# A change to a kernel

A Trainium2 kernel in raw Bass. Each change is traced through the code before it is run; then its result is given, and at the end why.

## The inputs

From the reference program:

~~~python
D_MODEL = 1024
BATCH = 1
SEQ = 512
DEPTH = 2
N_MIXERS = 2
N_A_LAYERS = (DEPTH + 1) // 2
N_B_LAYERS = DEPTH // 2
DIL_CONFIGS = ((128, 1), (512, 4), (2048, 16))
N_GROUPS = len(DIL_CONFIGS)
A_HEADS = 8
A_HEAD_DIM = 128
A_WIDTH = A_HEADS * A_HEAD_DIM
A_QKV_COLS = 3 * N_GROUPS * A_WIDTH
B_HEADS = 8
Q_LORA = 256
KV_LORA = 128
NOPE_DIM = 128
ROPE_DIM = 64
V_DIM = 128
QK_DIM = NOPE_DIM + ROPE_DIM
B_IN_COLS = Q_LORA + KV_LORA + ROPE_DIM
D_FF = 4 * D_MODEL
ROPE_THETA = 10000.0
EPS = 1e-6
Q_BLOCK = 128
NEG_FILL = -1e30
DEPTH_2 = 1
D_MIX = D_MODEL
D_ATTN = D_MIX // 2
D_LRU = D_MIX - D_ATTN
HEAD_DIM = 64
V_DIM_2 = 2 * HEAD_DIM
N_ATTN_HEADS = D_ATTN // V_DIM_2
N_LRU_BLOCKS = 8
LRU_BLOCK = D_LRU // N_LRU_BLOCKS
CONV_WIDTH = 4
CONV_PAD = (CONV_WIDTH // 2, CONV_WIDTH - 1 - CONV_WIDTH // 2)
LRU_C = 8.0
MIX_IN = 3 * D_ATTN + 2 * D_LRU
D_FF_2 = ((8 * D_MODEL // 3 + 127) // 128) * 128
N_SUB = 3
_first_inputs = second_inputs
def setup_inputs(seed=0):
    out = dict(first_inputs(seed))
    for name, value in second_inputs(seed + 1).items():
        if name != "x":
            out[name + "_2"] = value
    return out
def setup_inputs(seed=0):
    import zlib
    import numpy as np
    out = dict(_drawn_inputs(seed))
    spreads = {}
    factors = {'norm_mix': 3.663,
     'a_q_gain': 8.0,
     'a_k_gain': 8.0,
     'b_q_a_gain': 8.0,
     'b_kv_a_gain': 4.324,
     'b_q_gain': 8.0,
     'b_k_gain': 8.0,
     'b_ada_2': 4.08,
     'norm_g_2': 4.033,
     'lru_lambda_2': 25.167,
     'conv_w_2': 5.209,
     'conv_b_2': 8.0,
     'lru_w_gate_2': 5.924,
     'lru_b_gate_2': 8.0}
    for name, (base, spread) in spreads.items():
        noise = np.random.default_rng([zlib.crc32(name.encode()), seed]).standard_normal(out[name].shape)
        drawn = base * np.exp(spread * noise) if base else spread * noise
        out[name] = __import__('jax').numpy.asarray(drawn.astype(out[name].dtype))
    for name, factor in factors.items():
        out[name] = (out[name] * factor).astype(out[name].dtype)
    return out
~~~

## The kernel

This version passes the check below. Parts that the changes do not touch are left out, as marked.

~~~python
from contextlib import ExitStack
import numpy as np
import concourse.bass as bass
from concourse import mybir
F32 = mybir.dt.float32
F32R = mybir.dt.float32r
I32 = mybir.dt.int32
ALU = mybir.AluOpType
ACT = mybir.ActivationFunctionType
AX = mybir.AxisListType
P = 128
T = 512
# ... lines 13 to 22 left out
FFN_CHUNKS = 4
HID = 22
HALF = HID // 2
ADA_TILES = 9
# ... lines 27 to 33 left out
FFN_UNITS = 16 + 8 * (FFN_CHUNKS - 1)
# ... lines 35 to 48 left out
SW = 2 * (FFN_CHUNKS - 1)
# ... lines 50 to 60 left out
PLANS = [plan(n) for n in PAIRS]
BLOCKS = [len(p) for p in PLANS]
BLOCK0 = [sum(BLOCKS[:g]) for g in GROUPS_OF_PAIRS]
# ... lines 64 to 70 left out
HI_ORDER = [sorted(range(BLOCKS[g]), key=lambda b: (hi_step(g, b), b)) for g in GROUPS_OF_PAIRS]
LO_ORDER = [sorted(range(BLOCKS[g]), key=lambda b: (lo_step(g, b), b)) for g in GROUPS_OF_PAIRS]
# ... lines 73 to 89 left out
def place(u):
    return u - R2 + sum(BLOCKS[g] // 2 for g in GROUPS_OF_PAIRS if unit_after(g) <= u)
# ... lines 92 to 99 left out
def half_slot(g, b):
    return (2 * place(unit_after(g)) - BLOCKS[g] + b) % 8
def half_slot_copies():
    seen, uses = [0] * 8, {}
    for g in GROUPS_OF_PAIRS:
        for b in range(BLOCKS[g]):
# ... lines 106 to 122 left out
def build(nc, stream, twin, x_in, cols_in, crow_in, lam_in, pos_in, ada_in, gate_in, rope_in, consts_in, mask_in, out, stop="all"):
    with ExitStack() as ctx:
# ... lines 125 to 179 left out
        f_c = [at(f"f_c{layer}", [P, 2, T], arena + (64, 100)[layer] * KB) for layer in range(2)]
# ... lines 181 to 302 left out
        def block_high(g, b):
            return after("Z_hi", BLOCK0[g] + HI_ORDER[g].index(b))
        def block_low(g, b):
            return after("Z_lo", BLOCK0[g] + LO_ORDER[g].index(b))
# ... lines 307 to 338 left out
            if ends_unit(e):
                return after("mm", {7: U_BK, 15: U_BV, 19: U_BQ, 23: U_BQ + 1, 27: U_BQ + 2}[e])
            return after("B_out", sum(not ends_unit(f) for f in range(e)))
        rq = small[:, 8:40]
        def sum_event(nn, last=True):
            return sum(8 if n in (5, 6) else 2 for n in range(nn + last)) - last
        def scaled(nn, k):
            return after("N_s", 8 * sum(n not in (1, 2, 3) for n in range(nn)) + k)
        def collected(kind, nn, k):
            return after(kind + "_ac", 6 * nn + k - 1)
        FFN_IN = ((h_hi, h_lo), (g_hi, g_lo))
        FFN_SUMS = ((x_hi, x_lo), (z_hi, z_lo))
        def relu_event(c, n):
            return after("F_r", 20 * (c // 4) + (4 + 4 * (c % 4) if c % 4 else 0) + n)
        def y_added(yy, k, step=1):
            return after("Y_x", 2 * (KT * yy + k) + step)
        LAST_ON_PE = 5
        def last_scaled(k):
            return after("Y_x", 4 * KT + (k if k < LAST_ON_PE else LAST_ON_PE + 2 * (k - LAST_ON_PE)))
        def last_added(k):
            return after("Y_sq", 3 * KT + k) if k < LAST_ON_PE else after("Y_x", 4 * KT + LAST_ON_PE + 2 * (k - LAST_ON_PE) + 1)
        def last_bank(k):
            return bank((0, 1, 2, 3, 6)[k])
        def b_evacuated(e):
            return after("B_ea" if e % 2 == 0 else "B_ed", e // 2)
        def sw_out(ph, half, o):
            if o == KT - 1:
                return after("mm", sw_first(2 * ph + half) + SW_UNITS[2 * ph + half] - 1)
            return after("Sw_out", (2 * ph + half) * (KT - 1) + o)
        @program.sync
        def _(sp):
            def load_unit(u, sl, back=3):
                sp.wait_ge(*after("lo", u - back))
                sp.dma_start(raw[:, sl, :], stream[bass.ds(u, 1)].rearrange("a p n -> (a p) n")) \
                  .then_inc(S[f"raw{sl}"], 16)
            def load_ada(c, sl):
                sp.wait_ge(*after("AD", c - 3))
                sp.dma_start(ada_raw[:, sl, :], ada_in[bass.ds(c, 1)].rearrange("a p n -> (a p) n")) \
                  .then_inc(S[f"ada{sl}"], 16)
            sp.dma_start(x[:, 0:4, :], x_in[:, 0:4, :]).then_inc(S["x_in0"], 16)
            sp.dma_start(cols[:], cols_in).then_inc(S["col_in"], 16)
            load_unit(0, 0)
            sp.dma_start(x[:, 4:8, :], x_in[:, 4:8, :]).then_inc(S["x_in1"], 16)
            load_unit(1, 1)
            sp.dma_start(ones[:], consts_in[0]).then_inc(S["par_in"], 16)
            sp.dma_start(small[0:64, 8:12], lam_in).then_inc(S["par_in"], 16)
            load_unit(2, 2)
            sp.dma_start(a_cos[:], rope_in[0]).then_inc(S["tab_in"], 16)
            sp.dma_start(a_sin[:], rope_in[1]).then_inc(S["tab_in"], 16)
            sp.dma_start(ident[:], consts_in[1]).then_inc(S["tab_in"], 16)
            sp.dma_start(rotm[:], consts_in[2]).then_inc(S["tab_in"], 16)
            sp.dma_start(a_mask[:], mask_in).then_inc(S["msk_in"], 16)
            with sp.Fori(1, A_UNITS // 3) as i:
                for j in range(3):
                    load_unit(i * 3 + j, j)
            for u in range(U_AO, U_F0):
                load_unit(u, slot(u), back=3 if u < U_AO + 4 else 4)
            def load_block(g, b):
                p = 2 * (PAIR0[g] + PLANS[g][b][1])
                row, part = COPIED[PLANS[g][b][0]]
                if b < 8:
                    sp.wait_ge(*after("lo", unit_after(g) - 4 + b // 2))
                else:
                    raw_read(sp, g, b - 8)
                sp.dma_start(block(raw, g, b), twin[p + row, :, part * T:(part + 1) * T]).then_inc(S[f"cp{half_slot(g, b)}"], 16)
            def load_blocks(g, first, end):
                for b in range(first, end):
                    if PLANS[g][b][0] in COPIED:
                        load_block(g, b)
            def load_after_blocks(g, i):
                u = unit_after(g) + i
                raw_read(sp, g, BLOCKS[g] - 8 + 2 * i)
                raw_read(sp, g, BLOCKS[g] - 7 + 2 * i)
                sp.dma_start(raw[:, slot(u), :], stream[u]).then_inc(S[f"raw{slot(u)}"], 16)
            def ffn_loads(layer):
                sp.wait_ge(*after(("A_oL", "B_oL")[layer], HEADS - 1))
                sp.dma_start(crow[:], crow_in).then_inc(S["crow_in"], 16)
                if layer == 0:
                    sp.dma_start(b_cos[:], rope_in[2]).then_inc(S["btab"], 16)
                    sp.dma_start(b_sin[:], rope_in[3]).then_inc(S["btab"], 16)
# ... lines 419 to 452 stand in the diff
            ffn_loads(1)
            def swiglu_loads(c, begun=0):
                for u in range(begun, SW_UP[c]):
                    load_unit(sw_first(c) + u, slot(sw_first(c) + u), back=4)
                load_blocks(SW + c, 0, BLOCKS[SW + c])
                for i in range(4):
                    load_after_blocks(SW + c, i)
                for u in range(SW_UP[c] + 4, SW_UNITS[c]):
                    load_unit(sw_first(c) + u, slot(sw_first(c) + u), back=4)
            swiglu_loads(0, begun=2)
            swiglu_loads(1)
            for u in range(U_MI, U_S2):
                load_unit(u, slot(u), back=4)
            swiglu_loads(2)
            swiglu_loads(3)
            for k in (0, 1, 2, 5, 3, 6, 4, 7):
                sp.wait_ge(*last_added(k))
                sp.dma_start(out[:, k, :], x[:, k, :]).then_inc(S["out_st"], 16)
            sp.wait_ge(S["out_st"], 16 * KT)
        @program.gpsimd
        def _(pool):
            credits(pool, "lo")
            def add_block(g, b):
                p = 2 * (PAIR0[g] + PLANS[g][b][1])
                row, part = ADDED[PLANS[g][b][0]]
                pool.wait_ge(*copied(g, b))
                if g or PLANS[g][b][1]:
                    pool.wait_ge(S["ad_" + PLANS[g][b][0]], 16 * (PAIR0[g] + PLANS[g][b][1]))
                pool.dma_start(block(raw, g, b), twin[p + row, :, part * T:(part + 1) * T], accum_op=ALU.add) \
                    .then_inc(S["ad_" + PLANS[g][b][0]], 16)
            for g in GROUPS_OF_PAIRS:
                for b in range(BLOCKS[g]):
                    if PLANS[g][b][0] in ADDED:
                        add_block(g, b)
        @program.tensor
        def _(pe):
            credits(pe, "mm", "A_T", "A_PV")
            def mm3(o, whi, wlo, xh, xl, start, stop, read=pairs):
                xh, xl = read(xh), read(xl)
                nc.tensor.matmul(o, whi, xh, start=start, stop=False)
                nc.tensor.matmul(o, whi, xl, start=False, stop=False)
                return nc.tensor.matmul(o, wlo, xh, start=False, stop=stop)
            def unit(u, sl, o, xh, xl, ready=None):
                pe.wait_ge(*after("lo", u))
                for k in range(KT):
                    if ready:
                        pe.wait_ge(*ready(k))
                    last = mm3(o, tile_of(w_hi, sl, k), tile_of(w_lo, sl, k), xh[:, k, :], xl[:, k, :], k == 0, k == KT - 1)
                last.then_inc(S["mm"], 1)
            def units_together(u, slots, outs, xh, xl, ready, turn=range(KT)):
                pe.wait_ge(*after("lo", u + len(slots) - 1))
                for k in turn:
                    pe.wait_ge(*ready(k))
                    for sl, o in zip(slots, outs):
                        last = mm3(o, tile_of(w_hi, sl, k), tile_of(w_lo, sl, k), xh[:, k, :], xl[:, k, :], k == turn[0], k == turn[-1])
                        if k == turn[-1]:
                            last.then_inc(S["mm"], 1)
            def square_sums(nn, k):
                pe.wait_ge(*after("N_sq", 8 * nn + k))
                nc.tensor.matmul(bank(7), ones[:], sq[:, k % 2, :], start=(k == 0), stop=(k == KT - 1)) \
                  .then_inc(S["N_ms"], 1)
            def collected_sums(kind, nn):
                collected_first(kind, nn)
                collected_last(kind, nn)
            def collected_first(kind, nn):
                pe.wait_ge(*collected(kind, nn, 6))
                nc.tensor.matmul(bank(7), ones[:], nrm[:, 0, :], start=True, stop=False).then_inc(S[kind + "_ms"], 1)
            def collected_last(kind, nn):
                pe.wait_ge(*after(kind + "_sq", 8 * nn + 7))
                nc.tensor.matmul(bank(7), ones[:], sq[:, 1, :], start=False, stop=True).then_inc(S[kind + "_ms"], 1)
            def idle(n, event=None):
                if event is not None:
                    pe.wait_ge(*event)
                for _ in range(n):
                    nc.tensor.matmul(bank(6, P), ident[:], ones[:], start=True, stop=True)
            def idle_before(nn):
                idle(5)
                idle(4, after("N_rst", nn))
                idle(3, after("N_hi", 8 * nn))
            def norm_ready(nn):
# ... lines 533 to 657 left out
            def ffn(layer):
# ... lines 659 to 680 left out
                for i in range(1, FFN_CHUNKS):
# ... lines 682 to 685 left out
            def ffn_chunk(layer, i):
# ... lines 687 to 689 left out
                n = BLOCKS[g]
# ... lines 691 to 696 left out
                for b in range(n - 1):
                    strassen_block(g, b, FFN_IN[layer], FFN_SUMS[layer], left, layer if i == 1 else None)
                pe.wait_ge(*after("lo", u0))
                pe.wait_ge(*after("F_s", 8 * c + 5))
                for k in range(KT):
                    if k == 2:
                        strassen_block(g, n - 1, FFN_IN[layer], FFN_SUMS[layer], left)
# ... lines 704 to 719 left out
            def swiglu(ph, half):
# ... lines 721 to 739 left out
                for b in range(BLOCKS[g] - 1):
                    strassen_block(g, b, (h_hi, h_lo), (x_hi, x_lo), left, 2 + ph if half == 0 else None)
                for d in range(KT):
# ... lines 743 to 749 left out
                    for k in range(HALF):
                        if d == 0 and k == 3:
                            strassen_block(g, BLOCKS[g] - 1, (h_hi, h_lo), (x_hi, x_lo), left)
# ... lines 753 to 1051 left out
            for n in range(2, 20):
# ... lines 1053 to 1055 left out
                for k in range(KT):
                    at_step = n * MIX + k
                    if at_step in GATES_AT:
                        m_gates(GATES_AT.index(at_step))
                    if at_step in ROPE_AT:
                        m_rotate(ROPE_AT.index(at_step))
                    if at_step in VALUE_AT:
                        m_turn(VALUE_AT.index(at_step))
                    if at_step in SUM_AT:
                        c_sum(SUM_AT.index(at_step))
                    if at_step in SOFT_AT:
                        m = SOFT_AT.index(at_step)
# ... lines 1068 to 1097 left out
        def _(act):
# ... lines 1099 to 1143 left out
            def a_head(h, par, project=True, attend=True, h0=0):
                more = (h - h0) * 3
                for j in range(9):
                    n = 9 * h + j
                    if project:
                        split(U_A + n + 2, U_A + 9 * h0 + j + 2, more)
                        act.wait_ge(*after("mm", U_A + n))
                        if j < 2:
                            act.wait_ge(*after("A_vt", 3 * h - 2 + j))
                        elif j == 6:
                            act.wait_ge(*after("A_vt", 3 * h - 3))
                        else:
                            act.wait_ge(*after("A_qn", 6 * h + min(j - 2, 5)))
                        if j == 6:
                            v = bank((par + j) % 2).rearrange("p (r i) -> p r i", r=RES)
                            A(a_vc[:, 64:T].rearrange("p (i r) -> p r i", r=RES), v[:, :, 0:112], ACT.Copy)
                            A(a_vc[:, 0:64].rearrange("p (i r) -> p r i", r=RES), v[:, :, 112:128], ACT.Copy).then_inc(S["A_evac"], 1)
                        else:
                            if j < 6:
                                q = 6 * h + j
                                act.wait_ge(*after("A_ms", q - 2))
                                A(stored(sq[:, j % 2, :]), by_parity(bank((par + j) % 2)), ACT.Square).then_inc(S["A_sq"], 1)
                            A(a_raw[:, (par + j) % 2, :], bank((par + j) % 2), ACT.Copy).then_inc(S["A_evac"], 1)
                        if j < 6:
                            act.wait_ge(*after("A_sq", q))
                            A(w_hi[:, 3, (j % 2) * T:(j % 2 + 1) * T], sq[:, j % 2, :], ACT.Copy).then_inc(S["A_sh"], 1)
                        if 1 <= j < 7:
                            q = 6 * h + j - 1
                            act.wait_ge(*after("A_ms", q))
                            act.wait_ge(*after("A_qn", q - 2))
                            inverse_root(bank(7), rst[:, (j - 1) % 2, :], P, "A_ln", q, "A_rst")
                    if attend:
                        g = h - 1
                        for s in range(2):
                            if j in (0, 2):
                                act.wait_ge(*after("A_mx", 4 * g + j + s))
                                A(a_s[:, s, :], a_s[:, s, :], ACT.Exp, bias=small[:, s:1 + s], scale=-1.0,
                                  accum_out=small[:, 4 + s:5 + s]).then_inc(S["A_exp"], 1)
                            if j in (2, 4):
                                m = 4 * g + j - 2 + s
                                act.wait_ge(*after("A_T", m))
                                act.wait_ge(*after("A_PV", 4 * g - 1))
                                A(a_pt[:, j - 2 + s, :], bank(4 + s), ACT.Copy).then_inc(S["A_pt"], 1)
                        if j == 7:
                            act.wait_ge(*after("A_PV", 4 * g + 3))
                            A(a_oh[:, bass.ds(g, 1), :].rearrange("p a (c n) -> p (a c) n", c=2), by_parity(bank(6)), ACT.Copy).then_inc(S["A_oH"], 1)
            def outward(u0, rx, nn):
                for o in range(KT):
                    split(u0 + o + 2)
                    if o >= 1:
                        collected_squares("N", nn, o - 1, x[:, o - 1, :], after(rx[0], rx[1] + o - 1))
                        gained_high(o - 1, col("norm_ffn", 4 * (nn - 1) + o - 1), FFN_IN[nn // 2][0])
                collected_squares("N", nn, 7, x[:, 7, :], after(rx[0], rx[1] + 7))
                gained_high(7, col("norm_ffn", 4 * (nn - 1) + 7), FFN_IN[nn // 2][0])
            def condition(layer):
                act.wait_ge(S["crow_in"], 16 * (layer + 1))
                A(cexp[:], crow[:], ACT.Exp, scale=-1.0).then_inc(S["c_silu"], 1)
            def operand_high(n, j, src, to):
                act.wait_ge(*after("X_c", 4 * (4 * n + j) + 3))
                A(to[:, j, :, :], src, ACT.Copy).then_inc(S["X_hi"], 1)
            def f_high(c, k):
                act.wait_ge(*after("F_s", 8 * c + k))
                A(f_hi[:, k, :], f_g[:, (k // 2) % 2, 1 - k % 2, :], ACT.Copy).then_inc(S["F_hi"], 1)
            def ffn(layer):
                u0 = ffn_first(layer, 0)
                c = 4 * layer
                for j in range(16):
                    u = u0 + j
                    if j == 2:
                        nn = 1 + 2 * layer
                        act.wait_ge(*after("N_ms", sum_event(nn)))
                        inverse_root(bank(7), rst[:, 1, :], D, "N_ln", nn, "N_rst", -1.0)
                    if 2 <= j < 14:
                        split(u + 2)
                    if j < 8:
                        act.wait_ge(*after("mm", u))
                        act.wait_ge(*after("F_s", 8 * c + j - 2))
                        A(stored(f_r[:, j % 2, :]), by_parity(bank(j % 4)), ACT.Relu).then_inc(S["F_r"], 1)
                    if 1 <= j < 9:
                        act.wait_ge(*after("F_s", 8 * c + j - 1))
# ... lines 1224 to 1231 stand in the diff
                    if j == 14:
                        block_split(3 * layer, 3)
                        block_split(3 * layer, 2)
                    if j == 15:
                        block_split(3 * layer, 4)
                for i in range(1, FFN_CHUNKS):
                    ffn_chunk(layer, i)
            def ffn_chunk(layer, i):
                g = 3 * layer + i - 1
                c = 4 * layer + i
                u0 = unit_after(g)
                n = BLOCKS[g]
                last = i == FFN_CHUNKS - 1
                for b in range(n + 1):
                    kind, q = PLANS[g][b - 1] if b else (None, None)
                    if kind == "a11":
                        snap(g, b - 1, 0)
                        if q == 1:
                            act.wait_ge(*after("mm", u0 - 1))
                        if q:
                            f_high(c, 2 * q - 2)
                    if kind == "s3":
                        snap(g, b - 1, 1)
                    if kind == "s2":
                        snap(g, b - 1, 2)
                        if q:
                            f_high(c, 2 * q - 1)
                    if b == n:
                        f_high(c, KT - 2)
                    if kind == "s4":
                        act.wait_ge(*block_done(g, b - 1))
                        act.wait_ge(*combined(g, q, 0))
                        A(halves(f_g[:, q % 2, 0, :])[:, 1], by_parity(bank(3 * (q % 2), 256)), ACT.Copy).then_inc(S["F_r"], 1)
                    if b == n:
                        f_high(c, KT - 1)
                    for s in HI_ORDER[g]:
                        if hi_step(g, s) == b:
                            block_split(g, s)
                    if b in (n - 4, n - 2, n - 1, n):
                        split_after_blocks(g, (n - 4, n - 2, n - 1, n).index(b))
                if layer == 0 and i == 1:
                    act.wait_ge(*after("pre_v", 1))
                    A(small[:, 16:24], small[:, 32:40], ACT.Ln).then_inc(S["pre_a"], 1)
                for d in range(KT):
                    if 1 <= d < (7 if last else 5):
                        split(u0 + d + 3)
                    if not last and d == 5:
                        block_split(g + 1, 0)
                        block_split(g + 1, 1)
                    if not last and d == 6:
                        block_split(g + 1, 3)
                        block_split(g + 1, 2)
                    if not last and d == 7:
                        block_split(g + 1, 4)
                    if last and d >= 1:
                        collected_squares("N", 2 + 2 * layer, d - 1, x[:, d - 1, :], after("F_x", 8 * c + d - 1))
                        if layer == 0:
                            gained_high(d - 1, col("norm_mix", 8 + d - 1))
                if last:
                    collected_squares("N", 2 + 2 * layer, 7, x[:, 7, :], after("F_x", 8 * c + 7))
                    if layer == 0:
                        gained_high(7, col("norm_mix", 15))
            def block_split(g, b):
                kind, q = PLANS[g][b]
                if kind in COPIED:
                    act.wait_ge(*copied(g, b))
                if kind in ADDED:
                    act.wait_ge(*added(g, b))
                if kind in ("s2", "s4"):
                    act.wait_ge(*summed(g, q, (0, 1)[kind == "s4"]))
                act.wait_ge(*(block_done(g, b - 8) if b >= 8 else after("mm", unit_after(g) - 4 + b // 2)))
                A(block(w_hi, g, b), block(raw, g, b), ACT.Copy).then_inc(S["Z_hi"], 1)
            def split_after_blocks(g, i):
                u = unit_after(g) + i
                act.wait_ge(S[f"raw{slot(u)}"], 16 * (slot_use(u) + 1))
                act.wait_ge(*block_done(g, BLOCKS[g] - 7 + 2 * i))
                A(w_hi[:, slot(u), :], raw[:, slot(u), :], ACT.Copy).then_inc(S["hi"], 1)
            def snap(g, b, which):
                kind, q = PLANS[g][b]
                act.wait_ge(*block_done(g, b))
                if g or q:
                    act.wait_ge(*after("Z_c", 3 * (PAIR0[g] + q - 1) + (0, 2, 1)[which]))
                A(stored(s_n[:, which, :]), by_parity(bank(3 * (q % 2) + (0, 1, 0)[which], 256)), ACT.Copy).then_inc(S["Z_sn"], 1)
            def product_high(c, jj):
                q = HALF * c + jj
                act.wait_ge(*after("Sw_s", q))
# ... lines 1318 to 1320 left out
            def swiglu(ph, half):
# ... lines 1322 to 1330 left out
                if half == 0:
                    split(u0 + 3)
                    operand_high(2 + ph, 0, x_c[:, 0 % 2, :, :], x_hi)
                    operand_high(2 + ph, 1, x_c[:, 1 % 2, :, :], x_hi)
# ... lines 1335 to 1337 left out
                    operand_high(2 + ph, 2, x_c[:, 2 % 2, :, :], x_hi)
                    gate(1)
                    operand_high(2 + ph, 3, x_c[:, 3 % 2, :, :], x_hi)
# ... lines 1341 to 1357 left out
                for b in range(BLOCKS[g] + 1):
# ... lines 1359 to 1378 left out
                    if b in (BLOCKS[g] - 4, BLOCKS[g] - 2, BLOCKS[g] - 1, BLOCKS[g]):
                        split_after_blocks(g, (BLOCKS[g] - 4, BLOCKS[g] - 2, BLOCKS[g] - 1, BLOCKS[g]).index(b))
# ... lines 1381 to 1383 left out
                for i in range(4, HALF + (2, 3)[half]):
                    split(u0 + SW_UP[c] + i)
                    if c == 0 and i in (7, 9):
                        s = (7, 9).index(i)
# ... lines 1388 to 1620 left out
            norm(4, block_done(SW - 1, BLOCKS[SW - 1] - 1), lambda k: ada_col(0, 0, k), whole=True)
# ... lines 1622 to 1628 left out
            norm(5, block_done(SW + 1, BLOCKS[SW + 1] - 1), lambda k: ada_col(1, 0, k))
# ... lines 1630 to 1707 left out
            for n in range(20):
# ... lines 1709 to 1731 left out
                for k in range(KT):
                    at_step = n * MIX + k
                    if at_step in SOFT_AT:
                        m = SOFT_AT.index(at_step)
# ... lines 1736 to 1741 left out
                        if m in (7, 10, 14):
                            c_norm((7, 10, 14).index(m))
                        if m in (8, 11, 16):
                            c_high((8, 11, 16).index(m))
# ... lines 1746 to 1754 left out
                    if at_step in VALUE_AT:
                        m_value(VALUE_AT.index(at_step))
# ... lines 1757 to 1787 left out
        def _(dve):
# ... lines 1789 to 1980 left out
            def condition_kept(c):
                dve.wait_ge(*after("AD", ADA_TILES * c + ADA_TILES - 1))
                V.tensor_copy(ada[:, ADA_TILES * c:ADA_TILES * (c + 1)], small[:, 0:ADA_TILES]).then_inc(S["ADc"], 1)
# ... lines 1984 to 1998 left out
                s3, a22 = AT[g]["s3", q], AT[g]["a22", q]
                dve.wait_ge(*added(g, s3))
                dve.wait_ge(*copied(g, a22))
                sum_place(g, AT[g]["s2", q])
                V.tensor_tensor(block(raw, g, AT[g]["s2", q]), block(raw, g, s3), block(raw, g, a22), ALU.add).then_inc(S["Z_s"], 1)
            def second_weights_sum(g, q):
                s2, a12 = AT[g]["s2", q], AT[g]["a12", q]
                dve.wait_ge(*summed(g, q, 0))
                dve.wait_ge(*copied(g, a12))
                sum_place(g, AT[g]["s4", q])
                V.tensor_tensor(block(raw, g, AT[g]["s4", q]), block(raw, g, s2), block(raw, g, a12), ALU.add).then_inc(S["Z_s"], 1)
            def operand_sums(n, j, lower, upper, to):
                e = 4 * (4 * n + j)
                b11, b12 = (halves(lower)[:, t] for t in range(2))
                b21, b22 = (halves(upper)[:, t] for t in range(2))
                x1, x2 = (halves(to[:, 0, :])[:, t] for t in range(2))
                x3, x4 = (halves(to[:, 1, :])[:, t] for t in range(2))
                V.tensor_tensor(x1, b11, b12, ALU.subtract).then_inc(S["X_c"], 1)
                V.tensor_tensor(x3, b22, b12, ALU.subtract).then_inc(S["X_c"], 1)
                dve.wait_ge(*after("X_c", e))
                V.scalar_tensor_tensor(out=x2, in0=x1, scalar=-1.0, in1=b22, op0=ALU.mult, op1=ALU.subtract).then_inc(S["X_c"], 1)
                dve.wait_ge(*after("X_c", e + 2))
                V.scalar_tensor_tensor(out=x4, in0=x2, scalar=-1.0, in1=b21, op0=ALU.mult, op1=ALU.subtract).then_inc(S["X_c"], 1)
            def operand_low(n, j, src, hi, lo):
                dve.wait_ge(*after("X_hi", 4 * n + j))
                V.tensor_tensor(lo[:, j, :, :], src, f32(hi[:, j, :, :]), ALU.subtract).then_inc(S["X_lo"], 1)
            e_, u_, w_, z_ = small[:, 24:32], small[:, 32:40], small[:, 40:48], small[:, 48:56]
            lam = cols[:, COLS["lru_lambda"][0]:COLS["lru_lambda"][0] + 8]
            def rates(part):
                if part == 1:
                    link(V.tensor_scalar(w_, u_, -1.0, None, ALU.add))
                    link(V.tensor_scalar(z_, w_, 0.0, None, ALU.is_equal))
                    link(V.tensor_tensor(w_, w_, z_, ALU.add))
                    link(V.reciprocal(w_, w_))
                if part == 2:
                    dve.wait_ge(*after("pre_a", 3))
                    link(V.tensor_tensor(w_, w_, small[:, 16:24], ALU.mult))
                    link(V.tensor_tensor(w_, w_, z_, ALU.add))
                    link(V.tensor_tensor(w_, w_, e_, ALU.mult))
                    link(V.tensor_scalar(z_, lam, -1.0, 0.0, ALU.mult, ALU.max))
                    link(V.tensor_tensor(u_, w_, z_, ALU.add))
                if part == 3:
                    link(V.tensor_scalar(w_, u_, 8.0, None, ALU.mult))
                    link(V.tensor_scalar(z_, u_, -8.0, None, ALU.mult))
                    dve.wait_ge(*after("pre_a", 0))
                    link(V.tensor_tensor(small[:, 57:58], small[:, 15:16], small[:, 14:15], ALU.subtract))
                    link(V.tensor_scalar(small[:, 56:57], small[:, 57:58], -LAMBDA_INIT, None, ALU.add))
                    link(V.tensor_scalar(small[:, 58:59], col("subln"), 1.0 - LAMBDA_INIT, None, ALU.mult))
            def ffn_operands(layer, j):
                hi, lo = FFN_IN[layer]
                if j:
                    dve.wait_ge(*after("X_lo", 4 * layer + j - 1))
                for s in range(2):
                    V.tensor_tensor(f_x[layer][:, s, :], f32(hi[:, j + 4 * s, :]), f32(lo[:, j + 4 * s, :]), ALU.add).then_inc(S["X_h"], 1)
                dve.wait_ge(*after("X_h", 8 * layer + 2 * j + 1))
                operand_sums(layer, j, f_x[layer][:, 0, :], f_x[layer][:, 1, :], f_c[layer])
            def ffn(layer):
                u0 = ffn_first(layer, 0)
                c = 4 * layer
                g = 3 * layer
                for j in range(16):
                    u = u0 + j
                    if 2 <= j < 14:
                        low(u + 2, slot(u + 2))
                    if j < 8:
                        dve.wait_ge(*after("F_r", 20 * layer + j))
                        dve.wait_ge(*after("F_lo", 8 * c + j - 2))
                        V.tensor_tensor(stored(f_s[:, j % 2, :]), stored(f_r[:, j % 2, :]), by_parity(bank(j % 4)), ALU.mult).then_inc(S["F_s"], 1)
                    if 1 <= j < 9:
                        dve.wait_ge(*after("F_hi", 8 * c + j - 1))
                        V.tensor_tensor(f_lo[:, j - 1, :], f_s[:, (j - 1) % 2, :], f32(f_hi[:, j - 1, :]), ALU.subtract) \
                         .then_inc(S["F_lo"], 1)
                    if j < ADA_TILES:
                        condition_tile(c, j)
                    if j == 10:
                        condition_kept(c)
                    if j == 13:
                        block_low_part(g, 0)
                        block_low_part(g, 1)
                    if j == 14:
# ... lines 2079 to 2088 stand in the diff
                        ffn_added(c, u, j - 8, bank(j % 4))
                for i in range(1, FFN_CHUNKS):
                    ffn_chunk(layer, i)
            def ffn_chunk(layer, i):
                g = 3 * layer + i - 1
                c = 4 * layer + i
                u0 = unit_after(g)
                n = BLOCKS[g]
                last = i == FFN_CHUNKS - 1
                def combine(b, which):
                    kind, q = PLANS[g][b]
                    m = (0, 2, 1)[which]
                    src = bank(3 * (q % 2) + (2, 1, 0)[which], 256)
                    dst = halves(f_g[:, q % 2, (0, 1, 1)[which], :])[:, (0, 0, 1)[which]]
                    dve.wait_ge(*block_done(g, b))
                    dve.wait_ge(*snapped(g, q, m))
                    dve.wait_ge(*after("F_lo", 8 * c - 1 if i == 1 and q < 2 else 8 * c + 2 * q - 3))
                    V.tensor_tensor(dst, by_parity(src), stored(s_n[:, m, :]), ALU.add).then_inc(S["Z_c"], 1)
                def squared(q, row):
                    t = f_g[:, q % 2, row, :]
                    if row:
                        dve.wait_ge(*combined(g, q, 2))
                    else:
                        dve.wait_ge(*relu_event(c, q))
                    V.scalar_tensor_tensor(out=t, in0=t, scalar=0.0, in1=t, op0=(ALU.max, ALU.min)[row], op1=ALU.mult).then_inc(S["F_s"], 1)
                def f_low(k):
                    dve.wait_ge(*after("F_hi", 8 * c + k))
                    V.tensor_tensor(f_lo[:, k, :], f_g[:, (k // 2) % 2, 1 - k % 2, :], f32(f_hi[:, k, :]), ALU.subtract).then_inc(S["F_lo"], 1)
                for b in range(n + 1):
                    kind, q = PLANS[g][b - 1] if b else (None, None)
                    if kind == "a12":
                        combine(b - 1, 0)
                    if kind == "a22":
                        combine(b - 1, 1)
                    if kind == "s1":
                        combine(b - 1, 2)
                        squared(q, 1)
                    for s in LO_ORDER[g]:
                        if lo_step(g, s) == b:
                            block_low_part(g, s)
                    for m in range(1, PAIRS[g]):
                        if AT[g]["s2", m] - 4 == b:
                            first_weights_sum(g, m)
                        if AT[g]["s2", m] - 3 == b:
                            second_weights_sum(g, m)
                    if kind == "s3" and q:
                        f_low(2 * q - 2)
                    if kind == "a12" and q:
                        f_low(2 * q - 1)
                    if b in (n - 3, n - 1):
                        low(u0 + (n - 3, n - 1).index(b), slot(u0 + (n - 3, n - 1).index(b)))
                    if kind == "s4":
                        squared(q, 0)
                f_low(KT - 2)
                f_low(KT - 1)
                low(u0 + 2, slot(u0 + 2))
                low(u0 + 3, slot(u0 + 3))
                condition_tile(c, 0)
                for d in range(KT):
                    if 1 <= d < (7 if last else 5):
                        low(u0 + d + 3, slot(u0 + d + 3))
                    if not last and d == 5:
                        block_low_part(g + 1, 0)
                        block_low_part(g + 1, 1)
                    if not last and d == 6:
                        first_weights_sum(g + 1, 0)
                        block_low_part(g + 1, 3)
                        second_weights_sum(g + 1, 0)
                    condition_tile(c, d + 1)
                    if layer == 0 and i == 1 and d in (1, 2, 3):
                        rates(d)
                    if last and d >= 2:
                        collect("N", 2 + 2 * layer, d - 1)
                    if last and d >= 1 and layer == 0:
                        gained_low(2, d - 1, col("norm_mix", 8 + d - 1))
                    ffn_added(c, u0 + d, d, bank((0, 1, 2, 6)[d % 4]))
                condition_kept(c)
                if last and layer == 0:
                    gained_low(2, 7, col("norm_mix", 15))
            outward(U_AO, 1)
# ... lines 2169 to 2364 left out
            def swiglu(ph, half):
# ... lines 2366 to 2405 left out
                if half == 0:
# ... lines 2407 to 2409 left out
                    operand_low(2 + ph, 0, x_c[:, 0 % 2, :, :], x_hi, x_lo)
# ... lines 2411 to 2413 left out
                    operand_low(2 + ph, 1, x_c[:, 1 % 2, :, :], x_hi, x_lo)
                    unit_product(0)
                    operands(ph, 3)
                    operand_low(2 + ph, 2, x_c[:, 2 % 2, :, :], x_hi, x_lo)
# ... lines 2418 to 2420 left out
                    operand_low(2 + ph, 3, x_c[:, 3 % 2, :, :], x_hi, x_lo)
# ... lines 2422 to 2434 left out
                for b in range(BLOCKS[g] + 1):
# ... lines 2436 to 2454 left out
                    if b in (BLOCKS[g] - 3, BLOCKS[g] - 1):
                        lows(u0 + SW_UP[c] + (BLOCKS[g] - 3, BLOCKS[g] - 1).index(b) + 1)
# ... lines 2457 to 2575 left out
            for n in range(20):
                if n < 2:
                    low(U_MI + n + 3, slot(U_MI + n + 3))
                for k in range(KT):
# ... lines 2580 to 2582 left out
                    if at_step in SOFT_AT:
                        m = SOFT_AT.index(at_step)
                        if m in (8, 11):
                            c_norm((8, 11).index(m))
# ... lines 2587 to 2590 left out
                        if m in (1, 4, 6, 9, 11):
                            m_rope(3 + (1, 4, 6, 9, 11).index(m))
                        if m in (0, 2, 3, 5):
                            m_scan(0, (0, 2, 3, 5).index(m))
                        if m in (7, 8, 10, 12):
                            m_scan(1, (7, 8, 10, 12).index(m))
                        if m in (9, 12, 16):
                            c_low((9, 12, 16).index(m))
# ... lines 2599 to 2699 left out
def kernel(**inputs):
# ... lines 2701 to 2709 left out
    def ffn_units(w1, w2):
        up, down = units_by_column(w1), tiles(w2)
        for c in range(FFN_CHUNKS):
# ... lines 2713 to 2761 left out
    arrays = {
# ... lines 2763 to 2769 left out
        "ada_in": a["w_ada_2"][0].T.reshape(8 * ADA_TILES, P, D),
# ... lines 2771 to 2785 left out
~~~

## The check

Each version is built for the chip and then run in the instruction-level simulator with its race detector on. The run must end, and the outputs must be finite and agree with the reference within bounds. A version can fail by a data race, a semaphore race, a deadlock, NaN or inf, wrong values, a read of memory that it has not written, or a refusal by the build. The simulator fills memory that was never written with NaN and refuses most reads of bytes that still belong to an earlier tile.

## Change 1, to the kernel above

~~~diff
--- before.py
+++ after.py
@@ -419,34 +419,35 @@
                 u0 = ffn_first(layer, 0)
                 for j in range(16):
                     load_unit(u0 + j, slot(u0 + j), back=4)
-                    if 2 <= j < 2 + ADA_TILES:
+                    if 2 <= j < 2 + ADA_TILES + 3:
                         load_ada(4 * layer * ADA_TILES + j - 2, (j - 2) % 3)
                 for i in range(1, FFN_CHUNKS):
                     g = 3 * layer + i - 1
-                    c = 4 * layer + i
+                    a0 = (4 * layer + i) * ADA_TILES
                     u0 = unit_after(g)
-                    load_blocks(g, 0 if i == 1 else 4, 9)
-                    load_ada(c * ADA_TILES, 0)
-                    load_blocks(g, 9, 14)
-                    load_ada(c * ADA_TILES + 1, 1)
-                    load_blocks(g, 14, 19)
-                    load_ada(c * ADA_TILES + 2, 2)
-                    load_blocks(g, 19, BLOCKS[g])
+                    load_blocks(g, 0 if i == 1 else 8, BLOCKS[g])
                     for n in range(4):
                         load_after_blocks(g, n)
+                        if n == 1 and i > 1:
+                            load_ada(a0 + 2, 2)
                     for n in range(4, 8):
                         load_unit(u0 + n, slot(u0 + n), back=4)
-                        load_ada(c * ADA_TILES + n - 1, (n - 1) % 3)
+                        load_ada(a0 + n - 1, (n - 1) % 3)
                     if i < FFN_CHUNKS - 1:
                         load_blocks(g + 1, 0, 2)
                     else:
                         load_unit(u0 + 8, slot(u0 + 8), back=4)
-                    load_ada(c * ADA_TILES + 7, 1)
+                    load_ada(a0 + 7, 1)
                     if i < FFN_CHUNKS - 1:
                         load_blocks(g + 1, 2, 4)
                     else:
                         load_unit(u0 + 9, slot(u0 + 9), back=4)
-                    load_ada(c * ADA_TILES + 8, 2)
+                    load_ada(a0 + 8, 2)
+                    if i < FFN_CHUNKS - 1:
+                        load_blocks(g + 1, 4, 6)
+                        load_ada(a0 + 9, 0)
+                        load_blocks(g + 1, 6, 8)
+                        load_ada(a0 + 10, 1)
             ffn_loads(0)
             for u in range(U_BIN + 2, U_F1):
                 load_unit(u, slot(u), back=4)
@@ -1224,8 +1225,8 @@
                         if j == 1:
                             act.wait_ge(*after("mm", u0 - 1))
                         A(f_hi[:, j - 1, :], f_s[:, (j - 1) % 2, :], ACT.Copy).then_inc(S["F_hi"], 1)
-                    if j in (4, 8, 10, 12):
-                        operand_high(layer, (4, 8, 10, 12).index(j), f_c[layer][:], FFN_SUMS[layer][0])
+                    if j in (8, 10, 12, 14):
+                        operand_high(layer, (8, 10, 12, 14).index(j), f_c[layer][:], FFN_SUMS[layer][0])
                     if j == 13:
                         block_split(3 * layer, 0)
                         block_split(3 * layer, 1)
@@ -2079,10 +2080,10 @@
                         first_weights_sum(g, 0)
                         block_low_part(g, 3)
                         second_weights_sum(g, 0)
-                    if j in (6, 9, 11, 14):
-                        operand_low(layer, (6, 9, 11, 14).index(j), f_c[layer][:], *FFN_SUMS[layer])
-                    if j in (4, 8, 10, 12):
-                        ffn_operands(layer, (4, 8, 10, 12).index(j))
+                    if j in (9, 11, 13, 15):
+                        operand_low(layer, (9, 11, 13, 15).index(j), f_c[layer][:], *FFN_SUMS[layer])
+                    if j in (8, 10, 12, 14):
+                        ffn_operands(layer, (8, 10, 12, 14).index(j))
                     if j == 8:
                         dve.wait_ge(*after("N_rst", 1 + 2 * layer))
                     if j >= 8:
~~~

### Trace

1. Diff, in order.
 - SP, `ffn_loads`, first chunk: `2 <= j < 2 + ADA_TILES + 3` loads 12 `ada_raw` tiles instead of 9 (semaphores `ada0..2`, waits on `AD`).
 - SP, chunks 1 to 3: `c` becomes `a0`. The `load_ada` calls between block loads go. Blocks begin at 0 or 8 instead of 0 or 4. `load_ada(a0 + 2, 2)` comes at n == 1 for i > 1. A tail loads blocks 4..7 of g+1 and tiles a0+9 and a0+10 (`raw`, `cp*`, `ada*`).
 - ACT, `ffn`: `operand_high` moves from j = 4, 8, 10, 12 to 8, 10, 12, 14 (`f_c`, `X_c`, `X_hi`).
 - DVE, `ffn`: `operand_low` moves from 6, 9, 11, 14 to 9, 11, 13, 15; `ffn_operands` moves from 4, 8, 10, 12 to 8, 10, 12, 14 (`X_h`, `X_c`, `X_lo`).

2. Tile coverage for layer 0. The first chunk loads tiles 0..11 at j = 2..13. With i = 1, a0 = 9: tiles 9, 10, 11 are already in, `a0 + n - 1` for n = 4..7 gives 12..15, then 16, 17, 18, 19. With i = 2, a0 = 18: 18 and 19 are in, n == 1 gives 20, then 21..28. With i = 3, a0 = 27: 29, then 30..33, 34, 35, and no tail. Layer 1 begins at 36 and ends at 71, within the 8 × 9 tiles of `ada_in`. Each tile is loaded once, in ascending order, and the slot is the tile index mod 3, since every a0 is a multiple of 9.

3. Can a tile land in `ada_raw` while its slot is still being read? `load_ada` has `sp.wait_ge(*after("AD", c - 3))`, so tile 11 waits for the event of tile 8, the previous user of slot 2. Tile 18 waits for 15, tile 20 for 17. That wait also keeps a slot's two loads from being in flight together; the Trainium skill's page on DMA warns that when two loads in flight share a semaphore, a wait for the first one's count can pass before it has fully landed. `condition_tile` itself is left out, but its call order on DVE is unchanged. Closed by the `AD` wait.

4. Can SP block on those new waits? In the first chunk, j = 13 waits for `AD` 8, made in DVE iteration 8 by `condition_tile(c, j)`. DVE iteration 8 needs up to unit u0+10 through `low(u + 2, ...)`, issued by SP at j = 10. In the next iteration SP's unit u0+14 waits for `lo` of u0+10, from the same DVE iteration. No wait leads back to SP here.

5. The tail of chunk i. `load_ada(a0 + 9, 0)` needs tile a0+6, made at DVE d = 5. `load_ada(a0 + 10, 1)` needs tile a0+7, made at d = 6 by `condition_tile(c, d + 1)`, which stands after `first_weights_sum(g + 1, 0)` and `second_weights_sum(g + 1, 0)`. Those sums wait for copies of `s3`, `a22` and `a12` of pair 0. Are those copies all below block 8, which SP issues only afterwards? The plan builder is left out, so their indices cannot be read; with seven block kinds named per pair, indices below 8 are likely if a pair stays together. This stays open as a lesser risk.

6. The blocks moved earlier. For b = 4..7 of g+1, `load_block` waits for `after("lo", unit_after(g) - 4 + b // 2)`; with eight units per chunk this is units u0+6 and u0+7, whose lows DVE makes at d = 3 and d = 4. The raw half slots are therefore free when written, and the order of blocks on each `cp` semaphore does not change. This hunk's writes are guarded.

7. The single buffer `f_c[layer]` under the new steps. `ffn_operands(layer, 0)` at DVE j = 8 writes it; `operand_high` 0 at ACT j = 8 reads it after `after("X_c", 4 * (4 * n + j) + 3)`; `operand_low` 0 at DVE j = 9 waits for `X_hi` 0; `ffn_operands(layer, 1)` at j = 10 waits for `X_lo` 0. The chain repeats at 10/11, 12/13 and 14/15, and 15 is inside `range(16)`. Data order holds; what remains is each engine's program order at each step.

8. Step j = 8. DVE reaches `ffn_operands(layer, 0)` before its `N_rst` wait. ACT made `inverse_root` at j = 2 and then at j = 8 waits for `X_c` 3 (layer 0). Ahead of the operands, DVE at j = 8 needs `split` of u0+10 and `F_hi` 7, both ahead of `operand_high` in ACT's iteration. It completes. Steps 10 and 12 have only `split` and `low` of the same unit ahead; `condition_kept` at 10 waits on `AD` alone. At j = 13, ACT splits blocks 0 and 1, and DVE takes their lows and `operand_low` 2, whose `X_hi` 2 came at ACT j = 12.

9. Step j = 14, layer 0, ACT side. `2 <= j < 14` is false, so no split. `if j in (8, 10, 12, 14):` is now true and calls `operand_high(0, 3, ...)`, whose first line waits for `X_c` event 4·3 + 3 = 15, the last of the layer's sixteen. Only after it does the code reach `if j == 14:` with `block_split(3 * layer, 3)` and `block_split(3 * layer, 2)`.

10. Step j = 14, DVE side. The printed context gives, under `if j == 14:`, `first_weights_sum(g, 0)`, then `block_low_part(g, 3)`, then `second_weights_sum(g, 0)`. Only after these come the operand lines, where `ffn_operands(layer, 3)` makes `X_c` events 12..15. Before it, DVE has made 12 events, 0..11, from the calls at 8, 10 and 12. Events 12..15 depend on DVE passing `block_low_part(g, 3)`.

11. What does `block_low_part(g, 3)` need? Its body is left out. A low part is a raw block minus its high part in `w_hi`, and the high part of block 3 is written only by `block_split(0, 3)`, with `.then_inc(S["Z_hi"], 1)`. The helper `block_high(g, b)` returns exactly that event for `HI_ORDER`. By then ACT has done blocks 0 and 1 only, so `Z_hi` stands at 2 blocks and block 3 is next.

12. The cycle is then: ACT at `operand_high` 3 waits for DVE's `ffn_operands(0, 3)`; DVE stands earlier, at `block_low_part(g, 3)`, waiting for ACT's `block_split(0, 3)`, which follows `operand_high` 3. The Trainium skill's PSUM page gives ScalarE and VectorE queues as strict FIFO, so neither can step past its wait. Event index 15 is not negative, so no initial credit could stand in for it. In the earlier placement, operands 3 and its high came at j = 12, ahead of both block lines, and j = 14 held only `operand_low` 3 with `X_hi` already there.

13. Could anything break the loop? `X_c` is incremented only in `operand_sums` among the printed lines, and that runs on DVE. `Z_hi` is incremented in `block_split`, on ACT. Neither SP nor the PE supplies either event. The stall does not depend on timing.

14. Weighing: tile prefetch and block prefetch look guarded, with the plan indices of step 5 unprinted. The cycle at j = 14 in the first layer is met first, on every schedule, unless the unseen `block_low_part` lacked its wait on `Z_hi`, which a subtraction of the high part makes very unlikely. Forecast: ACT and DVE wait for each other for ever.

Verdict before the run: it deadlocks (chance of passing: 4 in 100).

### Result

The version deadlocked.

~~~text
DeadlockException: Deadlock detected!
simulate(): machine quiescent with 13 timeline(s) still parked — deadlock:
  Core 0: DVE waits for ACT, ACT waits for DVE.
  The program has branches, so an instruction said to be still to come may never run.
  Core 0: DVE is stuck at I-21831 (TensorTensor, kernel.py:1993): A_evac (Sem123) is 74 and must be >= 75. ACT I-16689 (Activation, kernel.py:1304) would add 1, but comes 2 instructions after I-16686, where ACT is stuck; 417 more instructions would add to it.
  Core 0: ACT is stuck at I-16686 (Activation, kernel.py:1204): A_qn (Sem130) is 60 and must be >= 64. DVE I-21840 (TensorTensor, kernel.py:2017) would add 1, but comes 5 instructions after I-21831, where DVE is stuck; 51 more instructions would add to it.
  Core 0: PL is stuck at I-1597 (EventSemaphore, just before kernel.py:482): msk_in (Sem115) is 32 and must be >= 48. SP I-301 (DMACopy, kernel.py:403) would add 16, but comes 5 instructions after I-294, where SP is stuck; 36 more instructions would add to it.
  Core 0: PE is stuck at I-4237 (Ma
~~~

## Trying a fix

Step 12 found it: ACT I-16686 is `operand_high` 3, its A_qn 60 of 64 lacking `X_c` 12..15; DVE I-21831, likely `block_low_part`, lacks one A_evac, 74 of 75, from `block_split` I-16689. ACT must split blocks 3 and 2 first; then both engines keep one order.

~~~diff
--- before.py
+++ after.py
@@ -1226,6 +1226,4 @@
                             act.wait_ge(*after("mm", u0 - 1))
                         A(f_hi[:, j - 1, :], f_s[:, (j - 1) % 2, :], ACT.Copy).then_inc(S["F_hi"], 1)
-                    if j in (8, 10, 12, 14):
-                        operand_high(layer, (8, 10, 12, 14).index(j), f_c[layer][:], FFN_SUMS[layer][0])
                     if j == 13:
                         block_split(3 * layer, 0)
@@ -1234,4 +1232,6 @@
                         block_split(3 * layer, 3)
                         block_split(3 * layer, 2)
+                    if j in (8, 10, 12, 14):
+                        operand_high(layer, (8, 10, 12, 14).index(j), f_c[layer][:], FFN_SUMS[layer][0])
                     if j == 15:
                         block_split(3 * layer, 4)
~~~

Block 3's high part now precedes the wait for `X_c` 15. Block 2 asks at most for a weights sum that DVE makes before `ffn_operands(layer, 3)`, so no wait leads back. Order within `Z_hi` and `X_hi` is unchanged, in both layers. What remains is the unprinted placement of `f_c` and `f_x`, now live until j = 15, and the prefetch tail of step 5, both hidden so far by the deadlock. Neither shows a printed fault, so passing is likely. Chance of passing: 83 in 100.

The patched version passed the check.

The pass confirms the cure for the cycle; the patched version was not run on a chip. The patch adds no wait and keeps the whole change. "ACT must split blocks 3 and 2 first" overstates: of the two, DVE's printed calls ahead of `ffn_operands(layer, 3)` take block 3 alone. "Block 2 asks at most for a weights sum" omits `block_split`'s `mm` wait; `f_x` is last read at j = 14, not "until j = 15". The placement of `f_c` is not "unprinted": its offset from `arena` is printed, and that of `f_x` is left out. Calling I-21831 `block_low_part` guessed at left-out lines. No run tested the prefetch hunk alone.

## Why change 1 failed

The deciding rule, from the skill page on PSUM, is that ScalarE and VectorE queues are strict FIFO: an increment written behind a blocked wait on the same engine cannot be made until that wait is met. Before the change, operand 3 ran at `j == 12`, so at `j == 14` ACT had no `operand_high` ahead of its block splits. A chip would hang as well (not run).

The trace in hindsight. Steps 9 to 12 decided it, and the message's values match steps 10 and 11. Step 11 rested on the left-out body of `block_low_part`. The message shows DVE waiting for an ACT block split, and the pass with that split moved forward agrees.

Step 5 left open whether blocks needed by the early weight sums load below block 8. The patched version keeps those tile and block loads unchanged and the run ends, so in the simulator no deadlock follows from them. Steps 3 and 6 closed the loads by printed waits; step 3 leaned on the left-out `condition_tile` and took its call order as unchanged, which the printed calls bear out. Step 8's list for j = 8 omits `condition_tile(c, 8)`, which also stands ahead of the operands on DVE; the run that ends shows no stall there.

To carry over. When a call is moved to another step of a software pipeline written out on two in-order engines, list both engines' program order around the new step. Check that no wait ahead of an increment that the other engine needs depends, directly or through a third engine, on an increment that the other engine makes only after its own wait.
